# A change to a kernel

A Trainium2 kernel in raw Bass. Each change is traced through the code before it is run; then its result is given, and at the end why.

## The inputs

From the reference program:

~~~python
D_MODEL = 1024
BATCH = 1
SEQ = 256
DEPTH = 1
CHUNK = 64
Q_BLOCK = 2 * CHUNK
HEAD_DIM = 64
CONV_CH = 256
CONV_W = 3
SB_HEADS = 6
FOX_HEADS = 6
SB_DIM = SB_HEADS * HEAD_DIM
FOX_DIM = FOX_HEADS * HEAD_DIM
D_MIX = CONV_CH + SB_DIM + FOX_DIM
D_IN = 3 * CONV_CH + 3 * SB_DIM + 3 * FOX_DIM + FOX_HEADS
N_MOD = 6
N_EXPERTS = 32
TOP_K = 4
D_EXPERT = D_MODEL
SWIGLU_ALPHA = 1.702
SWIGLU_LIMIT = 7.0
EPS = 1e-6
DEPTH_2 = 2
MIX_WIDTH = D_MODEL
A_HEADS = 4
A_HEAD_DIM = MIX_WIDTH // 2 // A_HEADS
A_WIDTH = A_HEADS * A_HEAD_DIM
B_HEADS = 4
B_HEAD_DIM = MIX_WIDTH // 2 // B_HEADS
B_WIDTH = B_HEADS * B_HEAD_DIM
IN_AB = A_WIDTH + 2 * B_WIDTH
CONV_WIDTH = 31
POOL_WINDOWS = (2, 4, 8, 16)
C_GROUPS = len(POOL_WINDOWS)
C_GROUP_DIM = D_MODEL // C_GROUPS
D_FF = int(math.ceil((8 * D_MODEL / 3) / 256) * 256)
N_EVEN = (DEPTH_2 + 1) // 2
N_ODD = DEPTH_2 // 2
RMS_EPS = 1e-6
LN_EPS = 1e-5
_drawn_inputs = setup_inputs
def setup_inputs(seed=0):
    out = dict(first_inputs(seed))
    for name, value in second_inputs(seed + 1).items():
        if name != "x":
            out[name + "_2"] = value
    return out
def setup_inputs(seed=0):
    import zlib
    import numpy as np
    out = dict(_drawn_inputs(seed))
    spreads = {}
    factors = {'sb_q_g': 5.083,
     'sb_k_g': 5.719,
     'fox_q_g': 5.285,
     'fox_k_g': 4.293,
     'router_b': 2.956,
     'b_mlp1': 23.988,
     'b_mlp2': 30.008,
     'conv_b_2': 4.16,
     'conv_ln_b_2': 7.661}
    for name, (base, spread) in spreads.items():
        noise = np.random.default_rng([zlib.crc32(name.encode()), seed]).standard_normal(out[name].shape)
        drawn = base * np.exp(spread * noise) if base else spread * noise
        out[name] = __import__('jax').numpy.asarray(drawn.astype(out[name].dtype))
    for name, factor in factors.items():
        out[name] = (out[name] * factor).astype(out[name].dtype)
    return out
~~~

## The kernel

This version passes the check below. Parts that the changes do not touch are left out, as marked.

~~~python
from contextlib import ExitStack
import numpy as np
import concourse.bass as bass
from concourse import mybir
F32 = mybir.dt.float32
F32R = mybir.dt.float32r
I32 = mybir.dt.int32
ALU = mybir.AluOpType
ACT = mybir.ActivationFunctionType
AX = mybir.AxisListType.X
NRING = 16
SCRATCH = 4096
UNIT = 2048
# ... lines 14 to 17 left out
NFF = 22
BIG = 1.0e30
C_IE, C_T1, C_T2, C_MS, C_CM, C_ONE, C_IOTA, C_END = 0, 384, 512, 640, 768, 1152, 1280, 1408
ROWS = ["norm1_g", "norm2_g", "out_norm_g", "mix0", "mix1", "ffn0", "ffn1"]
RID = {n: i for i, n in enumerate(ROWS)}
GAIN = {"mix0": "mix0", "ffn0": "ffn0", "ffn1": "ffn1"}
CB, CC, CU, SQ, SK, SV, FQ, FK, FV, FL = 0, 256, 512, 768, 1152, 1536, 1920, 2304, 2688, 3072
IN_COLS = [SQ, SK, FV, FQ, FK, SV]
IN_WIDE = [384, 384, 390, 384, 384, 384, 384, 384]
IN_BANKS = [(0, 1), (4, 5), (2, 6), (0, 1), (2, 0), (1, 2), (0, 1), (2, 0)]
PIECES = [(b, kp) for kps in ((0, 1), (2, 3)) for b in range(3) for kp in kps]
PIECES += [(b, kp) for b in range(3, 8) for kp in range(4)]
AT_PIECE = {bk: n for n, bk in enumerate(PIECES)}
# ... lines 31 to 37 stand in the diff
    t = np.zeros((128, C_END), np.float32)
    t[:, C_IE:C_IE + 384] = (np.arange(384)[None, :] == p + 128)
    t[:, C_T1:C_T1 + 128] = (p <= c)
# ... lines 41 to 48 left out
def dft_tables():
    def cs(n, scale):
        k = (np.arange(n)[:, None] * np.arange(n)[None, :]) % n
        a = 2.0 * np.pi * k / n
        return np.cos(a) * scale, np.sin(a) * scale
# ... lines 54 to 67 left out
        lo = np.clip(pos - w // 2, 0, 256)
        hi = np.clip(pos - w // 2 + w, 0, 256)
# ... lines 70 to 79 left out
    def tick(self, name=None):
        self.n += 1
        if name is not None:
            self.counts[name] = (self.key, self.n)
        return self.sem, 1
# ... lines 85 to 89 left out
LOADS = ["c", "const", "const2", "cumr", "x", "rows", "ab", "fb", "rb", "cw", "cwr", "vr", "gq", "rw", "ab2", "b1", "b2", "ps", "final", "out", "again"]
# ... lines 91 to 94 left out
def front_order():
    order = [("modA", k) for k in range(4)] + [("in", 0, 0), ("in", 1, 0), ("modB", 0), ("modB", 1), ("in", 2, 0)]
    order += [("modB", 2), ("modB", 3), ("in", 0, 1), ("in", 1, 1)]
    units = [(2, 1)] + [(b, hf) for b in range(3, 8) for hf in range(2)]
    for n, mods in enumerate(((0,), (1,), (2, 3), (4, 5), (6, 7))):
        order += [("ada", 1, k) for k in mods] + [("in", *units[n])]
    return order + [("in", *u) for u in units[5:]]
def bank_before(b, t):
    users = [(c, s) for c in range(8) for s in range(2) if IN_BANKS[c][s] == IN_BANKS[b][t] and c < b]
    return users[-1] if users else None
# ... lines 105 to 111 stand in the diff
        order += [("w1", e, k) for k in (2, 4, 6)]
        if e + 1 < NEXP:
            order += [("w1", e + 1, 0)]
        order += [("w2", e, k) for k in w2_order(e)]
    post = len(order)
    order += [("abc", c) for c in AB] + [("abr", kk) for kk in range(2)] + [("dft",), ("fm",)]
    order += [("outab", kk) for kk in range(4)]
    for l in range(2):
        if l:
            order += [("pool",), ("pmap",)]
        order += [(w, l, j) for j in range(NFF // 2) for w in ("gate", "up")]
        order += [("down", l, kk) for kk in range(NFF // 2)]
    units, uses, prior, at = {}, [0] * NRING, [None] * NRING, 0
    slots = list(range(8))
    for n, name in enumerate(order):
# ... lines 127 to 136 left out
        before = [prior[s]]
# ... lines 138 to 146 left out
def build(nc, I, out, counts, counting):
    with ExitStack() as ctx:
# ... lines 149 to 154 left out
        at_arena = at_ring + NRING * UNIT * 4
        def rounded(name, at, n):
            return nc.alloc_sbuf_tensor_at(name, [128, n], F32R, offset=at)[:, :]
        PS = ctx.enter_context(nc.psum_tensor("ps", [128, 8, 512], F32))
        PF = PS[:, :, :].rearrange("p b n -> p (b n)")
        sig = {f"{e}_{s}": Signal(f"{e}_{s}", sem(f"s_{e}_{s}"), counts)
               for e in ("pe", "dve", "act") for s in STAGES}
        sig["pe_w1b"] = Signal("pe_w1b", sem("s_pe_w1b"), counts)
        sig["pe_w2b"] = Signal("pe_w2b", sem("s_pe_w2b"), counts)
        sig["pool_front"] = Signal("pool_front", sem("s_pool_front"), counts)
        s_slot = [sem(f"s_slot{i}") for i in range(NRING)]
        s_load = {n: sem(f"s_load_{n}") for n in LOADS}
        def done(name):
            if counting and name not in counts:
                return sig["pe_ada"].sem, 1
            key, n = counts[name]
            return sig[key].sem, n
# ... lines 172 to 175 left out
        def landed(name):
            s, n, _ = units[held(name)[0]]
# ... lines 178 to 193 left out
        CT = lambda a, n=128, p0=0, p1=128: v1(o_c + a, n, p0, p1)
        ident = CT(C_IE + 128)
# ... lines 196 to 223 left out
        o_P = al(6144)
        o_rows = o_P
        PJ = v1(o_P, 6144).rearrange("p (t n) -> p t n", t=2)
# ... lines 227 to 239 left out
        Y = v1(o_ws, 2048).rearrange("p (t n) -> p t n", t=2)
# ... lines 241 to 266 left out
        MODS = [(0, PS[:, 0, 16:24].rearrange("p (c q) -> p q c", q=2)), (2, PS[:, 3, 0:8].rearrange("p (c q) -> p q c", q=2))]
        at_tail = at_ring + 8 * UNIT * 4
        hTH, hTL = (rounded(f"ht{n}", at_tail + 8192 * n, 2048).rearrange("p (k t) -> p k t", k=8) for n in range(2))
        in_bufs = [tuple(rounded(f"wp{q}{n}", at_tail + 16384 + 6272 * q + 3136 * n, 784) for n in range(2))
                   for q in range(5)]
        assert 16384 + 5 * 6272 <= 6 * UNIT * 4
        def in_view(b, t):
            if b < 6:
                return PJ[:, t, IN_COLS[b]:IN_COLS[b] + 384]
            return PJ[:, t, 0:768].rearrange("p (s c) -> p s c", s=3)[:, :, 128 * (b - 6):128 * (b - 6) + 128]
# ... lines 277 to 279 left out
        vw = [[PJ[:, :, c:c + 128] for c in (CU + 128 * g, o, o + 128)] for g, o in enumerate((FK, SK))]
        hr = [v1(o_s1 + 16 + kind * 24, 24) for kind in range(2)]
        mxs, sms = ([v1(o_s1 + o, 8), v1(o_s1 + o + 8, 4)] for o in (216, 228))
        gr = v1(o_s1 + 80, 32).rearrange("p (t g) -> p t g", t=2)
        segs = [(CB, 4, 0), (SQ, 6, 4), (FQ, 6, 10)]
# ... lines 285 to 291 stand in the diff
        o_rw = o_qk + 2048
        rw = v1(o_rw, 256).rearrange("p (k n) -> p k n", k=8)
# ... lines 294 to 318 left out
        HH, HL = (rounded_at(n, o, 2048).rearrange("p (t n) -> p t n", t=2)
# ... lines 320 to 331 left out
        LIN, GLU, SIG = [v1(o_mr, 512), v1(o_mr + 512, 512)], v1(o_mr + 1024, 512), v1(o_qk + 2048, 512)
# ... lines 333 to 397 left out
        rb = [rq[:, 4 + i:5 + i] for i in range(2)]
# ... lines 399 to 406 left out
        def gk(name):
            return lambda k: gcol[:, k, RID[name]:RID[name] + 1]
        def piece(st, n):
# ... lines 410 to 416 stand in the diff
                l = int(st[-1])
# ... lines 418 to 424 stand in the diff
                hi, lo = (w[:, 0:c].rearrange("p (k n) -> p k n", k=2) for w in (hi, lo))
            elif name[0] in ("abc", "gate", "up"):
                src = rows_of(name, 8)[:, :, m * 128:(m + 1) * 128]
                hi, lo = (w.rearrange("p (k n) -> p k n", k=8) for w in (hi, lo))
            elif name[0] == "abr":
                src = rows_of(name, 4)[:, 2 * m:2 * m + 2, :]
                hi, lo = (w.rearrange("p (k n) -> p k n", k=2) for w in (hi, lo))
            else:
                src = rows_of(name, 2)[:, m, :]
            return src, hi, lo, name, len(bufs)
        def emptied(name):
            kind = name[0]
# ... lines 437 to 443 stand in the diff
                    "up": lambda: (f"ffn{name[1]}", 4 * name[2] + 3),
                    "down": lambda: (f"ffn{name[1]}", 2 * NFF + 2 * name[2] + 1),
# ... lines 446 to 456 left out
        def mm3(pe, o, lh, ll, rh, rl, first, last):
            pe.matmul(o, lh, rh, start=first, stop=False)
            pe.matmul(o, lh, rl, start=False, stop=False)
            return pe.matmul(o, ll, rh, start=False, stop=last)
# ... lines 461 to 466 left out
        def _(pe):
# ... lines 468 to 475 left out
            def turn(src, m, bank, name):
                for k in (2 * m, 2 * m + 1):
                    for i in range(2):
                        o = (k % 2) * 256 + i * 128
                        t = pe.transpose(PS[:, bank, o:o + 128], src(i, k), ident)
                t.then_inc(*P.tick((name, m)))
# ... lines 482 to 494 left out
            def mod_turned(h):
                b, v = MODS[h]
                o = 3 * h, 16 - 16 * h
                pe.wait_ge(*done(f"mod {'AB'[h]}"))
# ... lines 499 to 501 left out
                t.then_inc(*P.tick(f"mod {'AB'[h]} turned"))
# ... lines 503 to 529 left out
            def project(*pieces):
                for n in pieces:
                    b, kp = PIECES[n]
                    w = IN_WIDE[b]
                    _, hi, lo, _, _ = piece("in", n)
# ... lines 535 to 638 left out
            def fx_w(g):
# ... lines 640 to 642 left out
                for t in range(2):
                    pe.wait_ge(*done(("land", 2, t)))
                weigh(g, 3 + 3 * g, FV, blocks, "fo")
            def conv(g):
                pe.wait_ge(*done(("vw", g)))
                pe.wait_ge(*done(("conv out", 0) if g else ("land", 6, 1)))
# ... lines 649 to 655 left out
                t.then_inc(*P.tick(("conv", g)))
# ... lines 657 to 699 left out
            conv(0)
# ... lines 701 to 703 left out
            conv(1)
# ... lines 705 to 707 left out
            def ada_half(name, k, bank):
                u = rows_of((name, k), 2)
                pe.wait_ge(*landed((name, k)))
                for q in range(2):
                    for c in range(2):
                        p = 64 * q + 32 * c
# ... lines 714 to 755 stand in the diff
            for i in range(2):
                out_tile(7, i, 0).then_inc(*P.tick(("attended", i, 0)))
            out_tile(6, 0, 1)
            out_tile(7, 0, 1).then_inc(*P.tick(("attended", 0, 1)))
            both = S_[:, :, 0].bitcast(F32)
            pe.wait_ge(*done("mod 2"))
# ... lines 762 to 765 left out
            t.then_inc(*P.tick("scale2 turned"))
            out_tile(6, 1, 1)
            out_tile(7, 1, 1).then_inc(*P.tick(("attended", 1, 1)))
            P = sig["pe_route"]
# ... lines 770 to 785 left out
            pe.wait_ge(s_load["rb"], 16)
# ... lines 787 to 799 left out
            pe.wait_ge(*done("parts kept"))
            pe.wait_ge(*done("cB"))
# ... lines 802 to 809 stand in the diff
            pe.matmul(PS[:, 2, 32:64], CT(C_T1), gt[:, 1, :], start=False, stop=True).then_inc(*P.tick("places"))
            pe.wait_ge(*done(("lgt", 1)))
# ... lines 812 to 814 left out
            for i in range(2):
                t = pe.transpose(PS[0:32, 2, i * 128:(i + 1) * 128], posm[:, i, :], ident)
            t.then_inc(*P.tick("pos turned"))
            P, P2 = sig["pe_moe"], sig["pe_moe2"]
            W1B, W2B = sig["pe_w1b"], sig["pe_w2b"]
            def gather(b, kk, bank):
                for k in (2 * kk, 2 * kk + 1):
# ... lines 822 to 825 left out
                t.then_inc(*P.tick(("gathered", b, kk)))
# ... lines 827 to 1204 left out
            for n in range(8):
                c = 2 * AB[n // 2] + n % 2
                _, hi, lo, _, _ = piece("ab", n)
# ... lines 1208 to 1216 left out
            for u in range(4):
                _, hi, lo, _, _ = piece("ab", 8 + u)
# ... lines 1219 to 1329 left out
            def ffn(l, then):
                st, gu = f"ffn{l}", 4 - 4 * l
                turned(st, 1)
                for j in range(NFF // 2):
                    bg, bu = [(gu, gu + 1), (gu + 2, gu + 3)][j % 2]
                    for bank in (bg, bu):
                        for m in range(2):
                            n = 4 * j + 2 * (bank == bu) + m
                            _, hi, lo, _, _ = piece(st, n)
# ... lines 1339 to 1347 left out
                def down(k, i, ns):
                    _, hi, lo, _, _ = piece(st, 2 * NFF + k)
# ... lines 1350 to 1402 left out
        def _(dve):
            V = sig["dve_ada"]
            def lo(st, n):
                src, h, l, _, _ = piece(st, n)
                dve.wait_ge(*done((st, "hi", n)))
                dve.tensor_tensor(l, src, h.bitcast(F32), ALU.subtract).then_inc(*V.tick((st, "lo", n)))
            def mod_done(b, bank):
                last = {"A": ("modA", 3), "B": ("modB", 3), 1: ("ada", 1, 7), 2: ("scale2", 3), 3: ("gate2", 3)}
                at = {"A": 0, "B": 2, 1: 1, 2: 2, 3: 0}[b]
                dve.wait_ge(*done(last[b]))
                dve.tensor_tensor(modr[:, at, :], PS[:, bank, :], modr[:, at, :], ALU.add).then_inc(*V.tick(f"mod {b}"))
            def a1s1(h):
                v, ks = MODS[h][1], slice(4 * h, 4 * h + 4)
# ... lines 1416 to 1445 left out
            dve.tensor_tensor(S_, halves[:, :, 0, :], halves[:, :, 1, :], ALU.add).then_inc(*V.tick("S"))
# ... lines 1447 to 1471 left out
            def land(b):
# ... lines 1473 to 1476 left out
                dve.tensor_copy(in_view(b, 1), in_psum(b, 1)).then_inc(*V.tick(("land", b, 1)))
# ... lines 1478 to 1486 left out
            def head_norm(kind, c0):
                seg, r = PJ[:, :, c0:c0 + 768], hr[kind]
# ... lines 1489 to 1571 left out
            def fo_kept(g):
# ... lines 1573 to 1575 left out
                for i in range(2):
                    rb = sms[g][:, (1 - i) * n:(2 - i) * n].rearrange("p (h o) -> p h o", o=1).to_broadcast([128, n, 64])
# ... lines 1578 to 1590 left out
            def y_sum(name, src, g0, n):
                dve.wait_ge(*done(("y squares", name)))
                dve.tensor_reduce(gr[:, :, g0:g0 + n], src.rearrange("p t (h d) -> p t h d", d=64), AX, ALU.add).then_inc(
                    *V.tick(("y sums", name)))
            def y_rec(part, g0, n):
                g = gr[:, :, g0:g0 + n]
                dve.wait_ge(*done(("y roots", part)))
                dve.reciprocal(g, g).then_inc(*V.tick(("y rec", part)))
            def y_norm(part, c0, n, g0):
                dve.wait_ge(*done(("y rec", part)))
                for g in range(2):
                    dve.wait_ge(*done(("fo", g)))
                for i in range(2):
                    rb = gr[:, i, g0:g0 + n].rearrange("p (g o) -> p g o", o=1).to_broadcast([128, n, 64])
                    dve.tensor_tensor(Y[:, i, g0 * 64:(g0 + n) * 64].rearrange("p (g d) -> p g d", d=64),
                                      PJ[:, i, c0:c0 + n * 64].rearrange("p (g d) -> p g d", d=64), rb,
                                      ALU.mult).then_inc(*V.tick("Y"))
# ... lines 1608 to 1645 left out
            dve.tensor_tensor(parts[:, 0:128], ident, CT(C_IOTA), ALU.mult).then_inc(*V.tick())
# ... lines 1647 to 1669 left out
            land(5)
# ... lines 1671 to 1678 left out
            land(6)
            los(30)
            conv_in(0)
            los(31)
            so_kept(0)
# ... lines 1684 to 1719 stand in the diff
                xs = X[:, i, ns * 512:(ns + 1) * 512]
                if n == 3:
                    for h in range(2):
                        dve.wait_ge(*done(("sq", "n2", h)))
                        dve.tensor_scalar(rb[h], sqs[h][0], 1.0 / 1024, 1e-6, ALU.mult, ALU.add).then_inc(
                            *V.tick(("rb", "n2", h)))
                    dve.wait_ge(*done("scale2 turned"))
# ... lines 1727 to 1740 left out
            dve.reciprocal(rr[0], rr[0]).then_inc(*V.tick(("rec", "n2", 0)))
# ... lines 1742 to 1746 left out
            dve.tensor_tensor(Jc, ident[0:32, 0:32], PS[0:32, 1, 100:101].to_broadcast([32, 32]), ALU.mult).then_inc(
                *V.tick("Jc"))
            dve.wait_ge(*done(("sd", "n2", 1)))
            dve.reciprocal(rr[1], rr[1]).then_inc(*V.tick(("rec", "n2", 1)))
            dve.wait_ge(*done("slot1"))
            dve.wait_ge(*done("parts"))
            dve.tensor_copy(parts, PS[:, 0, 0:256]).then_inc(*V.tick("parts kept"))
            dve.wait_ge(*done("shifts"))
            dve.tensor_copy(cB, PS[:, 1, 64:96]).then_inc(*V.tick("cB"))
            def h_rest(i, c0, c1):
                dve.wait_ge(*done(("HH", i)))
                for c in range(2):
                    dve.scalar_tensor_tensor(out=apart(HL[:, i, :], c0, c1)[:, :, c, :], in0=pairs(X[:, i, :], c0, c1)[:, :, c, :],
                                             scalar=rr[i], in1=apart(HH[:, i, :].bitcast(F32), c0, c1)[:, :, c, :],
                                             op0=ALU.mult, op1=ALU.subtract).then_inc(*V.tick(("HL", i)))
# ... lines 1762 to 1764 left out
            for i in range(2):
                dve.wait_ge(*done(("rec", "n2", i)))
# ... lines 1767 to 1783 left out
            dve.tensor_tensor(ce, ce, ngt.rearrange("p (t o) -> p t o", o=1).to_broadcast([128, 2, 32]), ALU.add).then_inc(
# ... lines 1785 to 1812 left out
            dve.tensor_tensor(ex, ex, gt, ALU.mult).then_inc(*V.tick("kept"))
            dve.wait_ge(*done("kept"))
            dve.tensor_reduce(nmx[:, 2:4], ex, AX, ALU.add).then_inc(*V.tick("ex sum"))
            dve.wait_ge(*done("ex sum"))
            dve.reciprocal(nmx[:, 2:4], nmx[:, 2:4]).then_inc(*V.tick("ex rec"))
# ... lines 1818 to 1823 stand in the diff
                    dve.tensor_scalar(XGT[0][:, k, :], PS[:, 4 + kk, (k % 2) * 256:(k % 2) * 256 + 256], a2[:, k:k + 1],
                                      sh2[:, k:k + 1], ALU.mult, ALU.add).then_inc(
                        *V.tick(("xgt", 0, kk) if k % 2 else None))
            V, V2 = sig["dve_moe"], sig["dve_moe2"]
            def sgt(Q, k, o, after, name):
                dve.wait_ge(*done(after))
# ... lines 1830 to 1832 left out
            def gates_kept(b):
                dve.wait_ge(*done(("slot gates", b)))
                dve.tensor_copy(gsl[:, 4 * b:4 * b + 4], PS[:, 3, 256:260]).then_inc(*V.tick(("gates kept", b)))
            def acc(tick, b, i, after, name):
                dve.wait_ge(*done(after))
                x = X[:, i, :].rearrange("p (g n) -> p g n", g=2)
                dve.tensor_tensor(x, PS[:, b:b + 2, :], x, ALU.add).then_inc(*tick(name))
            def glu(Q, s, b, nb, gs, after, n_in, n_hid, n_sig, n_out, o=0, turn=0):
                c = slice(o, o + 256 * nb)
                L, G = LIN[s][:, c], GLU[:, c]
# ... lines 1843 to 1848 left out
                dve.wait_ge(*done(after))
# ... lines 1850 to 1852 left out
                dve.scalar_tensor_tensor(out=L, in0=L, scalar=1.0, in1=G, op0=ALU.add, op1=ALU.mult).then_inc(
# ... lines 1854 to 1858 left out
            def ob(tick, s, bank, after, n_f, n_h, n_l):
                dve.wait_ge(*done(after))
                dve.tensor_tensor(OBF, PS[:, bank, :], G2R, ALU.mult).then_inc(*tick(n_f))
                dve.wait_ge(*done(n_h))
                dve.tensor_tensor(OBL[s], OBF, OBH[s].bitcast(F32), ALU.subtract).then_inc(*tick(n_l))
# ... lines 1864 to 1874 left out
            def xgt2(Q, x, nz, after, name):
                dve.wait_ge(*done(after))
# ... lines 1877 to 1882 left out
            def second(e):
                picks2(V2, e, CAP, MORE, ("picks2", e))
                dve.wait_ge(*done(("gathered2", e)))
                dve.tensor_copy(GLU, PS[:, 5, :]).then_inc(*V2.tick(("gathered2 kept", e)))
                sgt(V2, 3 + e % 2, CAP, ("slot gate2", e), ("sgt2", e))
                dve.tensor_copy(gsl2[:, e % 2:e % 2 + 1], PS[:, 3, 260:261]).then_inc(*V2.tick(("gate2 kept", e)))
# ... lines 1889 to 1899 left out
            for e in range(NEXP):
# ... lines 1901 to 1939 left out
                if more:
                    glu(V, 0, b0, 2, gsl[:, e:e + 1], ("w1", e, 7), ("glu in", e), ("hid", e), ("sigmoid", e), ("glu", e),
                        turn=4)
# ... lines 1943 to 2004 left out
            def scale(l, i):
# ... lines 2006 to 2010 left out
                dve.tensor_scalar(rb[i], sqs[i][0], 1.0 / 1024, 1e-6, ALU.mult, ALU.add).then_inc(*V.tick(("rb", l, i)))
# ... lines 2012 to 2205 left out
        def _(act):
            S = sig["act_ada"]
            def hi(st, n):
                src, h, _, name, nb = piece(st, n)
                act.wait_ge(*landed(name))
                if n >= nb:
                    act.wait_ge(*done((st, "used", n - nb)))
                act.activation(h, src, ACT.Copy).then_inc(*S.tick((st, "hi", n)))
# ... lines 2214 to 2238 left out
            def land(b):
# ... lines 2240 to 2256 left out
            def head_turn(kind):
                act.wait_ge(*done("g8"))
                act.wait_ge(*done("KZ zeroed" if kind else "QZ zeroed"))
                for c in range(2 + 2 * kind):
                    act.wait_ge(*done(("heads turned", kind, c // 2)))
                    for j in range(2):
                        p, o = 64 * j, c % 2 * 256
                        act.activation((KZ if c >= 3 else QZ)[p:p + 64, 2 * (c % 3) + j, :],
                                       PS[p:p + 64, 3 + c // 2, o:o + 256], ACT.Copy,
                                       scale=gq[2 * kind + (c >= 3)][p:p + 64, :]).then_inc(*S.tick(("qk act", kind)))
# ... lines 2267 to 2301 left out
            def fx_kept(g):
                act.wait_ge(*done(("ft", g)))
                act.wait_ge(*done(("so", g)))
                act.activation(FET[g], Z[g], ACT.Copy).then_inc(*S.tick(("fb", g)))
# ... lines 2306 to 2311 left out
            def y_root(part, g0, n):
                act.wait_ge(*done(("y sums", part)))
                act.activation(gr[:, :, g0:g0 + n], gr[:, :, g0:g0 + n], ACT.Sqrt, scale=1.0 / 64, bias=eps).then_inc(
                    *S.tick(("y roots", part)))
# ... lines 2316 to 2354 left out
            land(5)
# ... lines 2356 to 2361 left out
            land(6)
            fx_exp(0)
            y_square("sb", part(SV), part(SQ), ("so kept", 0), ("so kept", 1))
# ... lines 2365 to 2388 stand in the diff
                act.activation(G1B[:, hf * 512:(hf + 1) * 512], PS[:, 6 + hf, :], ACT.Copy).then_inc(*S.tick(("G1B", hf)))
            for n in range(6, 8):
                hi("out", n)
            act.wait_ge(s_load["b1"], 64)
            act.wait_ge(*done(("out", "used", 5)))
            act.activation(B1S, B1raw, ACT.Copy).then_inc(*S.tick("B1H"))
            S = sig["act_route"]
            def square2(i, ns):
# ... lines 2397 to 2400 left out
                if ns:
                    act.wait_ge(*S.now())
                    act.wait_ge(*done(("rb", "n2", i)))
                    act.activation(rr[i], sqs[i][1], ACT.Sqrt, scale=1.0 / 1024, bias=rb[i]).then_inc(
# ... lines 2405 to 2410 left out
            for k in range(4):
                act.wait_ge(*done(("x turned", k // 2)))
                act.activation(H2T[:, k, :], PS[:, 4 + k // 2, (k % 2) * 256:(k % 2) * 256 + 256], ACT.Copy,
                               scale=a2[:, k:k + 1]).then_inc(*S.tick(("h2T", k)))
            square2(1, 1)
            for i in range(2):
                act.wait_ge(*done(("rec", "n2", i)))
                for c in range(2):
                    act.activation(apart(HH[:, i, :], 0, 1024)[:, :, c, :], pairs(X[:, i, :], 0, 1024)[:, :, c, :], ACT.Copy,
                                   scale=rr[i]).then_inc(*S.tick(("HH", i)))
# ... lines 2421 to 2423 left out
            def xgt(b, kk, bank):
                act.wait_ge(*done(("gathered", b, kk)))
                for k in (2 * kk, 2 * kk + 1):
                    act.activation(XGT[b % 2][:, k, :], PS[:, bank, (k % 2) * 256:(k % 2) * 256 + 256], ACT.Identity,
                                   scale=a2[:, k:k + 1], bias=sh2[:, k:k + 1]).then_inc(
                        *S.tick(("xgt", b, kk) if k % 2 else None))
            def bias_rows(Q, e, name):
                act.activation(SB1[e % 2], S_[:, :, e:e + 1].to_broadcast([128, 2, 64]), ACT.Copy).then_inc(*Q.tick(name))
# ... lines 2432 to 2435 left out
            act.wait_ge(*done("gate2"))
            act.activation(G2R, PS[:, 6, :], ACT.Copy).then_inc(*S.tick("G2R"))
            S, S2 = sig["act_moe"], sig["act_moe2"]
            SM = S
            def sigmoid(Q, after, name, n=512):
                act.wait_ge(*done(after))
                act.activation(SIG[:, 0:n], GLU[:, 0:n], ACT.Sigmoid, scale=1.702).then_inc(*Q.tick(name))
            def at_(Q, s, after, name):
                act.wait_ge(*done(after))
                act.activation(AT[s], PS[:, 2, :], ACT.Copy).then_inc(*Q.tick(name))
            def obh(tick, s, after, name):
                act.wait_ge(*done(after))
                act.activation(OBH[s], OBF, ACT.Copy).then_inc(*tick(name))
            def rest(e, tick, tick2):
                n0 = S2.n if e < NEXP - 1 else n2
                with act.If(here > CAP):
                    act.wait_ge(*done(("a turned2", e)))
                    act.activation(AT[1][:, 0:256], PS[:, 2, 0:256], ACT.Copy).then_inc(*tick2(("at2", e)))
# ... lines 2454 to 2534 left out
            def high(l, i, qs):
                for q, b, ks in turns(l, i):
                    if q in qs:
                        act.wait_ge(*done(("n turned", l, i, q)))
                        for k in ks:
                            t = act.activation(HTH[:, k, 128 * i:128 * i + 128], turn_at(b, k, l, i), ACT.Copy,
                                               scale=gk(GAIN[l])(k))
# ... lines 2542 to 2704 left out
            act.activation(OUT[:, 1, 512:1024], OUT[:, 1, 512:1024], ACT.Copy, scale=rr[1]).then_inc(*S.tick(("out", 1, 1)))
        @block.gpsimd
        def _(pool):
            G = sig["pool_front"]
# ... lines 2709 to 2714 left out
            pool.wait_ge(*done("mod zeroed"))
# ... lines 2716 to 2730 left out
            pool.memset(v1(o_hT, 1536), 0.0).then_inc(*G.tick("KZ blank"))
            pool.wait_ge(*done("mod A turned"))
            pool.memset(modr[:, 0, :], 0.0).then_inc(*G.tick("mod 0 zeroed"))
            pool.wait_ge(*done("mod B turned"))
            pool.memset(modr[:, 2, :], 0.0).then_inc(*G.tick("mod 2 zeroed"))
            pool.wait_ge(*done("mod 0 zeroed"))
            pool.wait_ge(*done("mod 2 zeroed"))
# ... lines 2738 to 2740 left out
            pool.wait_ge(*G.now())
            pool.memset(KZ[64:66, 0:6:2, :], 1.0).then_inc(*G.tick())
            pool.memset(KZ[0:2, 1:6:2, :], 1.0).then_inc(*G.tick("KZ zeroed"))
# ... lines 2744 to 2749 left out
            pool.memset(QZ[64:66, 0:6:2, :], 1.0).then_inc(*G.tick())
            pool.memset(QZ[0:2, 1:6:2, :], 1.0).then_inc(*G.tick("QZ ones"))
# ... lines 2752 to 2754 left out
            def strict(g, after, name):
                n = 128 * len(HEADS[g])
                d = SL[g][:, n:3 * n].rearrange("p (b n) -> p b n", n=128)
                pool.wait_ge(*done(after))
                pool.tensor_tensor(d, d, CT(C_MS).rearrange("p (b n) -> p b n", b=1).to_broadcast(
                    [128, 2 * len(HEADS[g]), 128]), ALU.mult).then_inc(*G.tick(name))
            def tapped(g):
                pool.wait_ge(*done(("conv in", g)))
                pool.wait_ge(*done("cwb"))
                pool.wait_ge(*done(("heads turned", 1, 2)))
                for w in range(3):
                    pool.tensor_tensor(vw[g][w], PJ[:, :, CC + 128 * g:CC + 128 * g + 128],
                                       cwb[:, w:w + 1, 128 * g:128 * g + 128].to_broadcast([128, 2, 128]),
                                       ALU.mult).then_inc(*G.tick(("vw", g)))
# ... lines 2769 to 2771 left out
            pool.dma_start(rw.rearrange("p (m c) n -> p m (c n)", c=2),
                           I["router_w"][0].rearrange("(m p c) n -> p m (c n)", p=128, c=2)).then_inc(s_load["rw"], 16)
            for g in range(2):
# ... lines 2775 to 2791 stand in the diff
            for g in range(2):
                small("b2", B2[64 * g:64 * g + 32, :], I["b_mlp2"][0][:, 512 * g:512 * g + 512])
            pool.wait_ge(*done("B1H"))
            for g in range(2):
                p0 = 32 + 64 * g
                pool.tensor_tensor(B1S[p0:p0 + 32, :], B1raw[p0:p0 + 32, :], B1S[p0:p0 + 32, :].bitcast(F32),
                                   ALU.subtract).then_inc(*G.tick("B1S"))
            pool.wait_ge(*done(("HH", 1)))
            upper = v1(o_P + 2048, 512)
            pool.wait_ge(*done(("x1", 1, 1)))
            pool.wait_ge(*done(("rec", "n2", 1)))
            pool.wait_ge(*done("B1S"))
            pool.tensor_tensor(upper, X[:, 1, 512:1024], rr[1].to_broadcast([128, 512]), ALU.mult).then_inc(
                *G.tick("upper scaled"))
            pool.wait_ge(*done("upper scaled"))
            pool.wait_ge(*done(("HH", 1)))
            for c in range(2):
                pool.tensor_tensor(apart(HL[:, 1, :], 512, 1024)[:, :, c, :], pairs(upper, 0, 512)[:, :, c, :],
                                   apart(HH[:, 1, :].bitcast(F32), 512, 1024)[:, :, c, :], ALU.subtract).then_inc(
                    *G.tick("HL upper"))
            pool.wait_ge(*done(("HTL", "mix0", 1, 1)))
            pool.memset(v1(o_f + 1024, 4 * UP), 0.0).then_inc(*G.tick("u zeroed"))
            for h in range(2):
                for w in range(1, NPT):
# ... lines 2816 to 2820 left out
                    pool.tensor_tensor(pair(PC, h), pair(PC, h), tap_buf(h, w), ALU.add).then_inc(*G.tick(("tapped", h, w)))
# ... lines 2822 to 2826 left out
            for g in range(4):
                for c in range(2):
                    pool.tensor_scalar(pm[:, g, c, :], pm[:, g, c, :], gk("mix1")(2 * g + c), None, ALU.mult).then_inc(
                        *G.tick())
            pool.wait_ge(*G.now())
# ... lines 2832 to 2838 left out
        def _(sp):
            def fill(name, view, src):
                s, _, before = units[name]
# ... lines 2842 to 2862 left out
            def mod_half(part, k):
                for c in range(2):
                    rows = I["w_ada"][0][256 * k + 128 * c:256 * k + 128 * c + 128, 0:2048]
                    fill((part, k), lambda u: u[:, 1024 * c:1024 * c + 1024].rearrange("p (q n) -> p q n", q=2),
                         rows.rearrange("p (q h n) -> p h q n", q=2, h=2)[:, "AB".index(part[-1]), :, :])
# ... lines 2868 to 2870 left out
            for name in front_order():
                if name[0] in ("modA", "modB"):
                    mod_half(*name)
                else:
                    (w_in if name[0] == "in" else ada)(*name[1:])
                if name == ("in", 0, 1):
# ... lines 2877 to 2883 stand in the diff
                fill_rows(("gate2", k), I["w_ada"][0], k * 256, 2, 5120, 1024)
            def w1_rows(e, k):
                return I["w_mlp1"][0, e][k * 128:k * 128 + 256, :].rearrange("(p c) n -> p (c n)", c=2)
            def w1(e, ks):
                for k in ks:
# ... lines 2889 to 2936 left out
            for hf in range(2):
                c = slice(512 * hf, 512 * hf + 512)
                sp.wait_ge(*done(("out", 1, hf)))
# ... lines 2940 to 2955 left out
    arrays.update(const=constants(), dft=dft_tables(), pool=pool_tables())
# ... lines 2957 to 2962 left out
~~~

## The check

Each version is built for the chip and then run in the instruction-level simulator with its race detector on. The run must end, and the outputs must be finite and agree with the reference within bounds. A version can fail by a data race, a semaphore race, a deadlock, NaN or inf, wrong values, a read of memory that it has not written, or a refusal by the build. The simulator fills memory that was never written with NaN and refuses most reads of bytes that still belong to an earlier tile. The race detector takes semaphore waits and drains, with what follows from them, as order. Queue order serves between TensorE's matmuls and transposes, except in the row-tile case below; on another engine it does not order a compute instruction's write after an earlier compute instruction's read, whatever the distance. It also counts as data races, when nothing orders them, two engines on one PSUM bank and 32-partition quadrant, reads included; two matmuls from different row tiles of one tiling mode into one bank and quadrant; and two Pool instructions in which different Q7 cores both read or both write the same 16 partitions, the cores being counted from each operand's start partition. A wait on an engine's compute instruction covers its earlier compute instructions. Most reads of SBUF or PSUM bytes last written under another tensor's name are refused, padding included.

## Change 1, to the kernel above

~~~diff
--- before.py
+++ after.py
@@ -31,7 +31,11 @@
 HEADS = [range(4), range(4, 6)]
 AB = (0, 2, 1, 3)
 NPT = 13
-YB = (3, 6, 7, 5)
+YB = (5, 6, 7, 4)
+OUT_K = (2, 3, 4, 5, 0, 1, 6, 7)
+OUT_KK = (1, 2, 0, 3)
+YL_AT = (0, 6, 2, 5, 1, 3, 4, 7)
+Y_PARTS = {"sb": (2, 3, 4), "fox": (5, 6, 7), "conv": (0, 1)}
 def constants():
     p = np.arange(128)[:, None]
     c = np.arange(128)[None, :]
@@ -105,7 +109,7 @@
 def ring_order():
     order = front_order()
     first = len(order)
-    order += [("scale2", k) for k in range(4)] + [("out", kk) for kk in range(4)] + [("gate2", k) for k in range(4)]
+    order += [("scale2", k) for k in range(4)] + [("out", kk) for kk in OUT_KK] + [("gate2", k) for k in range(4)]
     experts = len(order)
     order += [("w1", 0, 0)]
     for e in range(NEXP):
@@ -285,7 +289,9 @@
         G1B = v1(o_P, 1024)
         XT = v1(o_P + 1024, 2048).rearrange("p (b n) -> p b n", b=4)
         yH = rounded("yh", at_arena + 4 * o_hT, 2048).rearrange("p (k t) -> p k t", k=8)
-        yL = rounded("yl", at_arena + 4 * (o_P + 4096), 2048).rearrange("p (k t) -> p k t", k=8)
+        yL_all = rounded("yl", at_arena + 4 * (o_P + 4096), 2048).rearrange("p (k t) -> p k t", k=8)
+        def yL(k):
+            return yL_all[:, YL_AT[k], :]
         out_bufs = [tuple(rounded(f"wo{q}{n}", at_arena + 4 * (at + 1024 * n), 1024) for n in range(2))
                     for q, at in enumerate((o_qk, o_ws + 2048, o_ws))]
         H2T = T2k.rearrange("p t n -> p (t n)").rearrange("p (k t) -> p k t", k=8)
@@ -410,7 +416,7 @@
             if st == "in":
                 name, bufs = ("in", PIECES[n][0], PIECES[n][1] // 2), in_bufs
             elif st == "out":
-                name, bufs = ("out", n // 2), out_bufs
+                name, bufs = ("out", OUT_K[n] // 2), out_bufs
             elif st == "ab":
                 name, bufs = ("abc", AB[n // 2]) if n < 8 else ("abr", n // 2 - 4), ab_bufs
             else:
@@ -418,7 +424,7 @@
                 name = (("gate", "up")[n % 4 // 2], l, n // 4) if n < 2 * NFF else ("down", l, (n - 2 * NFF) // 2)
                 bufs = ffn_bufs
             hi, lo = bufs[n % len(bufs)]
-            m = n % 2
+            m = OUT_K[n] % 2 if st == "out" else n % 2
             if name[0] == "in":
                 c = 2 * IN_WIDE[name[1]]
                 src = unit(name)[:, c * m:c * m + c].rearrange("p (k n) -> p k n", k=2)
@@ -437,7 +443,7 @@
             if kind in ("in", "out", "abc", "abr", "gate", "up", "down"):
                 st, n = {
                     "in": lambda: ("in", AT_PIECE[name[1], 2 * name[2] + 1]),
-                    "out": lambda: ("out", 2 * name[1] + 1),
+                    "out": lambda: ("out", 2 * OUT_KK.index(name[1]) + 1),
                     "abc": lambda: ("ab", 2 * AB.index(name[1]) + 1),
                     "abr": lambda: ("ab", 9 + 2 * name[1]),
                     "gate": lambda: (f"ffn{name[1]}", 4 * name[2] + 1),
@@ -714,42 +720,54 @@
                         t = pe.matmul(PS[p:p + 32, bank, :], cTp[:, 2 * k + c, :], u[:, c, q * 512:(q + 1) * 512],
                                       start=k == 0, stop=k == 3)
                 t.then_inc(*P.tick((name, k)))
-            pe.wait_ge(*done(("fb", 0)))
+            def y_turn(part):
+                for k in Y_PARTS[part]:
+                    for i in range(2):
+                        o = (k % 2) * 256 + i * 128
+                        t = pe.transpose(PS[:, YB[k // 2], o:o + 128], Y[:, i, k * 128:(k + 1) * 128], ident)
+                t.then_inc(*P.tick(("y turned", part)))
+            P = sig["pe_oproj"]
+            pe.wait_ge(*done("Y sb"))
+            pe.wait_ge(*done(("fo kept", 1)))
+            y_turn("sb")
+            P = sig["pe_front"]
+            for t in range(2):
+                pe.wait_ge(*done(("land", 7, t)))
             for k in range(4):
-                ada_half("scale2", k, 4)
-            pe.wait_ge(*done(("land", 7, 0)))
-            for k in range(4):
-                ada_half("gate2", k, 2)
+                ada_half("scale2", k, 2)
             P = sig["pe_oproj"]
             pe.wait_ge(*done("Y"))
-            pe.wait_ge(*done("Y sb"))
-            for m in range(4):
-                turn(lambda i, k: Y[:, i, k * 128:(k + 1) * 128], m, YB[m], "y turned")
-            def out_tile(k, i, ns):
-                _, hi, lo, _, _ = piece("out", k)
+            y_turn("fox")
+            pe.wait_ge(*done("Y conv"))
+            y_turn("conv")
+            def out_tile(n, i, ns):
+                _, hi, lo, _, _ = piece("out", n)
+                k = OUT_K[n]
                 c = slice(512 * ns, 512 * ns + 512)
-                return mm3(pe, PS[:, 2 * i + ns, :], yH[:, k, i * 128:(i + 1) * 128], yL[:, k, i * 128:(i + 1) * 128],
-                           hi[:, c], lo[:, c], k == 0, k == 7)
-            def out_piece(k):
-                pe.wait_ge(*done(("out", "lo", k)))
-                if k % 2 == 0:
-                    pe.wait_ge(*done(("yL", k // 2)))
+                return mm3(pe, PS[:, 2 * i + ns, :], yH[:, k, i * 128:(i + 1) * 128], yL(k)[:, i * 128:(i + 1) * 128],
+                           hi[:, c], lo[:, c], n == 0, n == 7)
+            def out_piece(n):
+                pe.wait_ge(*done(("out", "lo", n)))
+                pe.wait_ge(*done(("yL", OUT_K[n])))
                 for ns in range(2):
                     for i in range(2):
-                        t = out_tile(k, i, ns)
-                t.then_inc(*P.tick(("out", "used", k)))
-            pe.wait_ge(*done("mod 3"))
+                        t = out_tile(n, i, ns)
+                t.then_inc(*P.tick(("out", "used", n)))
+            pe.wait_ge(*done(("conv out", 1)))
+            pe.wait_ge(*done("mod 2"))
             out_piece(0)
             out_piece(1)
             out_piece(2)
             for hf in range(2):
-                pe.wait_ge(*done(("yL", 1 + hf)))
+                for k in (2 + 2 * hf, 3 + 2 * hf):
+                    pe.wait_ge(*done(("yL", k)))
                 mod_row(6 + hf, 2, hf).then_inc(*P.tick(("gate1", hf)))
             out_piece(3)
             out_piece(4)
             out_piece(5)
             pe.wait_ge(*done(("out", "lo", 6)))
-            pe.wait_ge(*done(("yL", 3)))
+            for k in OUT_K[6:]:
+                pe.wait_ge(*done(("yL", k)))
             for i in range(2):
                 out_tile(6, i, 0)
             pe.wait_ge(*done(("out", "lo", 7)))
@@ -802,8 +820,8 @@
             for i in range(2):
                 t = pe.matmul(PS[:, 1, i * 32:(i + 1) * 32], parts[:, i * 128:(i + 1) * 128], J, start=True, stop=True)
             t.then_inc(*P.tick("logits"))
-            for n in range(9):
-                pe.matmul(PS[:, 3, 128 * (n % 4):128 * (n % 4) + 128], ident, ident, start=True, stop=True)
+            for k in range(4):
+                ada_half("gate2", k, 3)
             pe.wait_ge(*done("chosen"))
             pe.matmul(PS[:, 2, 0:32], CT(C_T1), gt[:, 0, :], start=True, stop=True)
             pe.matmul(PS[:, 2, 32:64], ones, gt[:, 0, :], start=True, stop=False)
@@ -1684,36 +1702,39 @@
             so_kept(1)
             fx_mask(1)
             fx_max(1)
+            y_sum("sb", PJ[:, :, SV:SV + 384], 4, 6)
             land(7)
             conv_in(1)
             conv_out(0)
-            y_sum("sb", PJ[:, :, SV:SV + 384], 4, 6)
+            y_rec("sb", 4, 6)
             fx_rec(0)
             y_sum("conv 0", vw[0][0], 0, 2)
             fx_rec(1)
             fo_kept(0)
             lo("out", 0)
             fo_kept(1)
+            lo("out", 1)
             conv_out(1)
             y_sum("fox", PJ[:, :, FV:FV + 384], 10, 6)
             y_sum("conv 1", vw[1][0], 2, 2)
             V = sig["dve_oproj"]
-            y_rec("fox", 4, 12)
+            def y_low(*ks):
+                for k in ks:
+                    o, g = (k % 2) * 256, gk("out_norm_g")(k)
+                    dve.wait_ge(*done(("yH", k)))
+                    dve.scalar_tensor_tensor(out=yL(k)[:, :], in0=PS[:, YB[k // 2], o:o + 256], scalar=g,
+                                             in1=yH[:, k, :].bitcast(F32), op0=ALU.mult, op1=ALU.subtract).then_inc(
+                        *V.tick(("yL", k)))
+            y_rec("fox", 10, 6)
+            y_rec("conv 1", 0, 4)
             y_norm("fox", FQ, 6, 10)
-            y_rec("conv 1", 0, 4)
-            y_norm("conv 1", CB, 4, 0)
-            lo("out", 1)
+            y_low(2)
             dve.wait_ge(s_load["ab2"], 64)
-            mod_done(2, 4)
-            mod_done(3, 2)
-            for m in range(4):
-                dve.wait_ge(*done(("yH", m)))
-                for k in (2 * m, 2 * m + 1):
-                    o, g = (k % 2) * 256, gk("out_norm_g")(k)
-                    dve.scalar_tensor_tensor(out=yL[:, k, :], in0=PS[:, YB[m], o:o + 256], scalar=g,
-                                             in1=yH[:, k, :].bitcast(F32), op0=ALU.mult, op1=ALU.subtract).then_inc(
-                        *V.tick(("yL", m) if k % 2 else None))
-            for n in range(2, 8):
+            mod_done(2, 2)
+            y_low(3, 4, 5)
+            lo("out", 2)
+            y_low(0, 1, 6, 7)
+            for n in range(3, 8):
                 lo("out", n)
             dve.wait_ge(*done(("G1B", 1)))
             for n, (i, ns) in enumerate(((0, 0), (1, 0), (0, 1), (1, 1))):
@@ -1818,6 +1839,7 @@
             dve.wait_ge(*done("ex rec"))
             dve.tensor_tensor(gate, ex, nmx[:, 2:4].rearrange("p (t o) -> p t o", o=1).to_broadcast([128, 2, 32]),
                               ALU.mult).then_inc(*V.tick("gate"))
+            mod_done(3, 3)
             for kk in (1, 3):
                 dve.wait_ge(*done(("gathered", 0, kk)))
                 for k in (2 * kk, 2 * kk + 1):
@@ -2365,24 +2387,32 @@
             fx_exp(1)
             land(7)
             fx_kept(0)
+            y_root("sb", 4, 6)
             y_square("conv 0", vw[0][0], part(CB, 128), ("conv out", 0))
             fx_kept(1)
             act.wait_ge(*done(("fz", 1)))
             hi("out", 0)
+            act.wait_ge(*done(("fo", 1)))
+            hi("out", 1)
             y_square("fox", part(FV), part(FQ), ("fo kept", 0), ("fo kept", 1))
             y_square("conv 1", vw[1][0], part(CB + 128, 128), ("conv out", 1))
             S = sig["act_oproj"]
-            y_root("fox", 4, 12)
+            def y_high(part, *ks):
+                act.wait_ge(*done(("y turned", part)))
+                for k in ks:
+                    o = (k % 2) * 256
+                    act.activation(yH[:, k, :], PS[:, YB[k // 2], o:o + 256], ACT.Copy, scale=gk("out_norm_g")(k)).then_inc(
+                        *S.tick(("yH", k)))
+            y_high("sb", 2, 3)
+            y_root("fox", 10, 6)
             y_root("conv 1", 0, 4)
-            act.wait_ge(*done(("fo", 1)))
-            hi("out", 1)
-            for m in range(4):
-                act.wait_ge(*done(("y turned", m)))
-                for k in (2 * m, 2 * m + 1):
-                    o = (k % 2) * 256
-                    act.activation(yH[:, k, :], PS[:, YB[m], o:o + 256], ACT.Copy, scale=gk("out_norm_g")(k)).then_inc(
-                        *S.tick(("yH", m)))
-            for n in range(2, 6):
+            y_high("sb", 4)
+            y_high("fox", 5)
+            act.wait_ge(*done(("y turned", "conv")))
+            hi("out", 2)
+            y_high("conv", 0, 1)
+            y_high("fox", 6, 7)
+            for n in range(3, 6):
                 hi("out", n)
             for hf in range(2):
                 act.wait_ge(*done(("gate1", hf)))
@@ -2775,17 +2805,18 @@
                 strict(g, ("se", g), ("sb", g))
             for g in range(2):
                 tapped(g)
-            pool.wait_ge(*done(("y rec", "fox")))
-            for g in range(2):
-                pool.wait_ge(*done(("fo", g)))
-            c0, n, g0 = segs[1]
-            for i in range(2):
-                rb = gr[:, i, g0:g0 + n].rearrange("p (g o) -> p g o", o=1).to_broadcast([128, n, 64])
-                pool.tensor_tensor(Y[:, i, g0 * 64:(g0 + n) * 64].rearrange("p (g d) -> p g d", d=64),
-                                   PJ[:, i, c0:c0 + n * 64].rearrange("p (g d) -> p g d", d=64), rb,
-                                   ALU.mult).then_inc(*G.tick("Y sb"))
-            pool.wait_ge(*done("Y"))
-            pool.wait_ge(*done("Y sb"))
+            def y_norm(seg, after, name):
+                c0, n, g0 = seg
+                pool.wait_ge(*done(("y rec", after)))
+                for i in range(2):
+                    rb = gr[:, i, g0:g0 + n].rearrange("p (g o) -> p g o", o=1).to_broadcast([128, n, 64])
+                    pool.wait_ge(*done(("fo", i)))
+                    pool.tensor_tensor(Y[:, i, g0 * 64:(g0 + n) * 64].rearrange("p (g d) -> p g d", d=64),
+                                       PJ[:, i, c0:c0 + n * 64].rearrange("p (g d) -> p g d", d=64), rb,
+                                       ALU.mult).then_inc(*G.tick(name))
+            y_norm(segs[1], "sb", "Y sb")
+            y_norm(segs[0], "conv 1", "Y conv")
+            pool.wait_ge(*done("Y conv"))
             for j in range(4):
                 small("b1", B1raw[32 * j:32 * j + 32, :], I["b_mlp1"][0][:, j // 2 * 1024:j // 2 * 1024 + 1024])
             pool.wait_ge(*done(("out", "used", 5)))
@@ -2877,7 +2908,7 @@
                     small("const2", v1(o_c + 384, C_END - 384), I["const"][:, 384:C_END])
             for k in range(4):
                 fill_rows(("scale2", k), I["w_ada"][0], k * 256, 2, 4096, 1024)
-            for kk in range(4):
+            for kk in OUT_KK:
                 fill_rows(("out", kk), I["w_out"][0], kk * 256, 2, 0, 1024)
             sp.wait_ge(*done(("in", "used", 31)))
             for k in range(4):
~~~

### Trace

1. The diff, in order.
   - Constants: `YB` goes from `(3, 6, 7, 5)` to `(5, 6, 7, 4)`. `OUT_K`, `OUT_KK`, `YL_AT` and `Y_PARTS` are new.
   - `ring_order`: "out" units follow `OUT_KK`, and the sp fill loop matches.
   - `yL` becomes a function that permutes 256-wide blocks through `YL_AT`.
   - `piece`/`emptied`: "out" names and halves come from `OUT_K`.
   - PE: `y_turn` per part; scale2 moves from bank 4 to 2; gate2 moves to pe_route in bank 3, replacing nine dummy matmuls; `out_tile` is indexed by n; waits on ("yL", k) are per k.
   - DVE: `y_sum`/`y_rec` for sb come earlier; `y_low` per k; `mod_done(2, 2)`; `mod_done(3, 3)` after "gate".
   - ACT: `y_root` sb is early; `y_high` per k with tick ("yH", k).
   - Pool: `y_norm` for "Y sb" and "Y conv".

2. Do `OUT_K` and `OUT_KK` agree? n=0,1 give k=2,3, unit 1, halves 0,1. n=4,5 give k=0,1, unit 0. n=6,7 give unit 3. `emptied` for unit 1 takes 2*0+1=1, for unit 0 takes 2*2+1=5, and for unit 3 takes 7. Each is the last piece of its unit, so the ring bookkeeping holds. Accumulation starts at n == 0 and ends at n == 7, which is right in banks 0 to 3.

3. `YL_AT` = (0, 6, 2, 5, 1, 3, 4, 7) is a permutation of 0..7, so the blocks are disjoint and stay in the 2048 columns. Both writer and reader go through `yL(k)`. Block order now decides which bytes of `o_P + 4096` are written first: k=2 writes block 2, k=3 block 5, k=4 block 1. The old contents are PJ columns of t=1 from 1024 up: block 2 is columns 1536 to 1791, in SV, which Pool reads only for segments whose start the left-out lines would confirm. This stays open, since some `y_norm` reads follow from left-out `segs` uses.

4. Does the new PE order hang? "Y sb" (Pool) needs ("y rec", "sb") (DVE), which needs ("y roots", "sb") (ACT), which needs ("y sums", "sb"), issued on DVE before `land(7)`. ACT's `y_root("sb", 4, 6)` comes after its own `land(7)` and `fx_kept(0)`, neither of which waits on `y_turn` in the printed lines. Then "Y" needs ("y roots", "fox"), after `y_high("sb", 2, 3)`, which needs the already issued `y_turn("sb")`. No cycle is visible.

5. scale2 in bank 2: PE waits for ("land", 7, 0) and ("land", 7, 1), and `IN_BANKS[7]` is (2, 0), so bank 2 has been emptied. `out_piece(0)` writes bank 2 only after "mod 2", where DVE read it. This closes on `pe.wait_ge(*done("mod 2"))`. gate2 in bank 3 comes after the logits; out_tile (1, 1) used bank 3 and DVE read it for x1. The norm chain and "parts kept" come later than that read. `mod_done(3, 3)` precedes the slot-gate use of bank 3 in program order on DVE, while PE's own next write there is in left-out lines.

6. Which bank does each transpose take? k=2,3 use `YB[1]` = 6 at offsets 0 and 256. k=4,5 use `YB[2]` = 7. k=6,7 use `YB[3]` = 4. k=0,1 use `YB[0]` = 5. The part "sb" is (2, 3, 4) and "fox" is (5, 6, 7), so bank 7 is shared by two parts: k=4 written in `y_turn("sb")`, k=5 in `y_turn("fox")`.

7. Is ACT's read of k=4 finished before PE writes k=5 in bank 7? ACT order: `y_high("sb", 2, 3)`, `y_root("fox", 10, 6)`, `y_root("conv 1", 0, 4)`, `y_high("sb", 4)`. PE waits `done("Y")`, ticked by DVE's `y_norm("fox", ...)`. DVE had waited ("y roots", "fox") and ("y roots", "conv 1"). Both precede `y_high("sb", 4)` on ACT, so neither covers it. PE may therefore write PS[:, 7, 256:512] while ACT reads PS[:, 7, 0:256]. The Trainium skill's PSUM page says disjoint columns of one bank and quadrant still collide between engines.

8. DVE's `y_low(4)` on bank 7: it waits ("yH", 4) only. PE's `y_turn("fox")` needs nothing from DVE after "Y", so DVE's bank 7 read is also unordered with PE's k=5 transpose, and with ACT's `y_high("fox", 5)` read.

9. Are DVE and ACT kept apart inside one part? Take conv. ACT runs k=0 from bank 5, ticks ("yH", 0), then runs k=1 from bank 5 at offset 256. DVE's `y_low(0, 1, 6, 7)` waits ("yH", 0) and reads PS[:, 5, 0:256]. Its earlier wait, ("out", "hi", 2), sits before `y_high("conv", 0, 1)` on ACT. Nothing puts ACT's k=1 read before or after DVE's k=0 read. The removed code named both activations ("yH", m), so `done` gave the count of the second and DVE entered the bank after ACT had left. k=6,7 in bank 4 repeat it.

10. Is k=2,3 in bank 6 safe? DVE reaches `y_low(2)` after ("y roots", "fox"), a later ACT instruction than k=3. The wait covers earlier ones, so this pair closes.

11. Operands elsewhere: `yL(k)[:, :]` is [128, 256] against a 256-wide PSUM slice and a 256-wide yH view. Pool's `y_norm` touches only SBUF. `y_high` keeps Copy with a pointer scale. No build refusal follows, and values would be intact apart from the collisions.

12. Weighing: the bank 7 pair (ACT k=4 against PE k=5) is met first, and the bank 5 and bank 4 ACT/DVE reads have no order in any printed line. These are PSUM bank conflicts, present whatever the values. Step 3's overlay is less certain. The forecast is a data race.

Verdict before the run: it fails with a data race (chance of passing: 5 in 100).

### Result

The version failed with a data race.

~~~text
PsumBankConflict: PSUM bank conflict (core 0): PE WRITE(ps) and the earlier Activation READ(ps) both use PSUM bank 7, partitions 0-31, and nothing orders them: the earlier instruction is Activation instruction #114 and engine PE is only synchronized with Activation instructions through #113.
Prior Instruction I-33243 : ACT Activation wait:S[s_pe_oproj]>=1 out=[dt.float32r@yh_61_set+1024:[[2048, 128], [1, 256]]] in=[dt.float32@ps_set+3584:[[4096, 128], [1, 256]], 0, dt.float32@arena_set+3486:[[23512, 128], [1, 1]], 0] func=ActivationFunctionType.Copy  update:S[s_act_oproj]++1
Current Instruction I-894 :  PE Matmult wait:S[s_dve_oproj]>=4 out=[dt.float32@ps_set+3840:[[4096, 128], [1, 128]]] in=[dt.float32@arena_set+128:[[23512, 128], [1, 128]], dt.float32@arena_set+17736:[[23512, 128], [1, 128]]] start_tensor_calc=True stop_tensor_calc=True is_transpose=True tile_size=(128, 128) tile_position=(0, 0) 
~~~

## Trying a fix

Steps 7 to 9 found it: ps+3584 is k=4, ps+3840 is k=5, both bank 7, and s_dve_oproj>=4 covers ACT only through #113. PE needs ("yH", 4), and `y_low` each pair's second activation. Pool's b1 load also lost its wait on "Y", likely protecting overlaid PJ bytes.

~~~diff
--- before.py
+++ after.py
@@ -738,4 +738,5 @@
             P = sig["pe_oproj"]
             pe.wait_ge(*done("Y"))
+            pe.wait_ge(*done(("yH", 4)))
             y_turn("fox")
             pe.wait_ge(*done("Y conv"))
@@ -1722,5 +1723,5 @@
                 for k in ks:
                     o, g = (k % 2) * 256, gk("out_norm_g")(k)
-                    dve.wait_ge(*done(("yH", k)))
+                    dve.wait_ge(*done(("yH", k | 1)))
                     dve.scalar_tensor_tensor(out=yL(k)[:, :], in0=PS[:, YB[k // 2], o:o + 256], scalar=g,
                                              in1=yH[:, k, :].bitcast(F32), op0=ALU.mult, op1=ALU.subtract).then_inc(
@@ -2817,4 +2818,5 @@
             y_norm(segs[1], "sb", "Y sb")
             y_norm(segs[0], "conv 1", "Y conv")
+            pool.wait_ge(*done("Y"))
             pool.wait_ge(*done("Y conv"))
             for j in range(4):
~~~

PE enters bank 7 again only after ACT has read k=4, and DVE enters each bank only after ACT's second read, which follows both transposes. No cycle arises: ("yH", 4) needs only the sb transposes and the roots, and ("yH", 5) needs "Y", which DVE has already issued. The remaining risk is in left-out lines: the late "mod 3", bank 3 in the routing stage, and overlays that relied on the old waits. Chance of passing: 77 in 100.

The patched version passed the check.

The pass confirms that the three waits together end the collisions and bring no deadlock; no run tested a hunk alone, and it was not run on a chip. The two `yH` waits cure the fault, giving up PE's early entry into bank 7 and the overlap of DVE's even-k reads with ACT's odd-k reads. Moving k=4 into the "fox" part, for both the transpose and ACT's read, would also end PE's conflict in bank 7. Pool's wait on "Y" guessed at where `B1raw` lies, in left-out lines, and may be more order than needed.

## Why change 1 failed

The message shows PE's write and ACT's read at disjoint columns of one bank and quadrant, and the Trainium skill's PSUM page says that this collides and that two readers on different engines collide as well. In the earlier kernel each bank had one `turn`, and ACT waited for it. The tick ("yH", m) stood for both of ACT's reads, so DVE entered after the second.

The page reports `PSUM_COLLISION` and wrong data for colliding readers, so a run on the chip could raise that error and read wrong data when the two overlap (not run).

The trace in hindsight. Step 7 decided it, after step 6 found the shared bank. One step is false. Step 3: "whose start the left-out lines would confirm": `segs = [(CB, 4, 0), (SQ, 6, 4), (FQ, 6, 10)]` is printed, and Pool's two `y_norm` calls read from CB and SQ, so not from SV. The second fault, step 9's, is not in the message. The patched version removes it with `dve.wait_ge(*done(("yH", k | 1)))`, which makes DVE wait for the pair's second activation. The same wait covers step 8's DVE read of bank 7, since ("yH", 5) follows PE's k=5 transpose. The pass also leaves no objection by the checker to step 3's overlay. Step 5 left PE's next write to bank 3 to lines not printed, and the pass shows no objection there either.

To carry over. When PSUM transposes are regrouped by data source, list the bank of each index and keep every pair that shares a bank and quadrant in one group, unless a wait orders the earlier reader before the next write or every reader of that bank waits for its last transpose. When per-pair ticks become per-index ticks, check that a second engine's accesses to that bank are still ordered against each of the first engine's.
